# A change to a kernel

A Trainium2 kernel in raw Bass. Each change is traced through the code before it is run; then its result is given, and at the end why.

## The inputs

From the reference program:

~~~python
D_MODEL = 1024
BATCH = 1
SEQ = 256
DEPTH = 2
HEAD_DIM = 64
N_Q_HEADS = 8
N_KV_HEADS = 2
GQA_GROUP = N_Q_HEADS // N_KV_HEADS
WINDOW = 128
ROPE_THETA = 10000.0
RET_HEADS = 4
RET_QK_DIM = 128
RET_V_DIM = 2 * RET_QK_DIM
RET_CHUNK = 128
RET_THETA = 10000.0
D_FF = 4 * D_MODEL
EPS = 1e-6
ATT_Q = N_Q_HEADS * HEAD_DIM
ATT_KV = N_KV_HEADS * HEAD_DIM
RET_QK = RET_HEADS * RET_QK_DIM
RET_V = RET_HEADS * RET_V_DIM
SPLIT_SIZES = (ATT_Q, ATT_KV, ATT_KV, RET_QK, RET_QK, RET_V, RET_V, D_MODEL, D_MODEL)
W_IN = sum(SPLIT_SIZES)
SPLIT_POINTS = tuple(int(v) for v in np.cumsum(SPLIT_SIZES)[:-1])
ATT_WIDTH = D_MODEL // 2
HEAD_DIM_2 = 128
ATT_HEADS = ATT_WIDTH // HEAD_DIM_2
ROT_DIM = HEAD_DIM_2 // 4
ROPE_THETA_2 = 500000.0
MOBA_BLOCK = 256
MOBA_TOPK = 3
Q_CHUNK = 128
POOL_WIDTH = D_MODEL // 2
POOL_WINDOWS = (2, 4, 8, 16)
POOL_GROUPS = len(POOL_WINDOWS)
POOL_GROUP_W = POOL_WIDTH // POOL_GROUPS
EVEN_IN = 4 * ATT_WIDTH + 2 * POOL_WIDTH
S5_STATE = 64
def setup_inputs(seed=0):
    out = dict(first_inputs(seed))
    for name, value in second_inputs(seed + 1).items():
        if name != "x":
            out[name + "_2"] = value
    return out
def setup_inputs(seed=0):
    import zlib
    import numpy as np
    out = dict(_drawn_inputs(seed))
    spreads = {}
    factors = {'o_lam_re_2': 8.0,
     'o_b_re_2': 2.979,
     'o_b_im_2': 3.315,
     'o_c_re_2': 2.919,
     'o_c_im_2': 3.127,
     'o_glu_b_2': 8.0,
     'o_ln_b_2': 8.0}
    for name, (base, spread) in spreads.items():
        noise = np.random.default_rng([zlib.crc32(name.encode()), seed]).standard_normal(out[name].shape)
        drawn = base * np.exp(spread * noise) if base else spread * noise
        out[name] = jnp.asarray(drawn.astype(out[name].dtype))
    for name, factor in factors.items():
        out[name] = (out[name] * factor).astype(out[name].dtype)
    return out
~~~

## The kernel

This version passes the check below. Parts that the changes do not touch are left out, as marked.

~~~python
from contextlib import ExitStack
import concourse.bass as bass
import numpy as np
from concourse import mybir
F32 = mybir.dt.float32
F32R = mybir.dt.float32r
ALU = mybir.AluOpType
ACT = mybir.ActivationFunctionType
AX_X = mybir.AxisListType.X
P = 128
D = 1024
SEQ = 256
DEPTH = 2
T = SEQ // P
KD = D // P
COLS = 512
KP = 4
EPS = 1e-6
FF = 4 * D
F_GROUPS = FF // COLS
ROWS_MOVED = 1 + F_GROUPS
MOVES = 2 + ROWS_MOVED
STORES = 2 * T + ROWS_MOVED
# ... lines 24 to 31 left out
BLOCK = 32
BLOCKS = P // BLOCK
# ... lines 34 to 42 left out
HALF = 4
# ... lines 44 to 60 left out
AKV_WIDTH = 256
# ... lines 62 to 65 left out
PIECE_MLP = PIECE_O + 4
UP_AHEAD = 3
MLP_STEPS = [("up", f) for f in range(UP_AHEAD)]
for f in range(F_GROUPS):
    MLP_STEPS += [("down", f)] + ([("up", f + UP_AHEAD)] if f + UP_AHEAD < F_GROUPS else [])
UP_PIECE = [PIECE_MLP + 2 * MLP_STEPS.index(("up", f)) for f in range(F_GROUPS)]
DOWN_PIECE = [PIECE_MLP + 2 * MLP_STEPS.index(("down", f)) for f in range(F_GROUPS)]
ARENA = 19968
RAW_THIRD = 8192
# ... lines 75 to 81 stand in the diff
USE_UP = USE_O + 2
USES = USE_UP + F_GROUPS
E_PIECE = DEPTH * PIECES
E_OUT_PIECE = E_PIECE + 12
O_PIECE = E_OUT_PIECE + 4
GLU_PIECE = O_PIECE + 10
PW_PIECE = GLU_PIECE + 2
O_OUT_PIECE = PW_PIECE + 1
ALL_PIECES = O_OUT_PIECE + 4
E_USE = DEPTH * USES
# ... lines 92 to 109 left out
SPLIT_RING = 3
# ... lines 111 to 113 left out
PHASES = 2
X_PHASE, MLP_PHASE = range(PHASES)
# ... lines 116 to 137 left out
    before = np.where(part[None, :] > part[:, None], 0.0, NEG)
# ... lines 139 to 150 left out
    at, where = 0, {}
# ... lines 152 to 156 left out
def build_program(nc, ins, consts, where, out):
    ctx = ExitStack()
    with ctx:
        def sb(name, shape, dt=F32):
            return ctx.enter_context(nc.sbuf_tensor(name, shape, dt))
        def sem(name):
            return ctx.enter_context(nc.semaphore(name))
# ... lines 164 to 176 left out
        hT_hi, hT_lo = hT[:, :, 0, :], hT[:, :, 1, :]
# ... lines 178 to 182 left out
        p2_rows = nc.alloc_sbuf_tensor_at("p2_rows", [P, 2, BLOCKS, 2 * 3, BLOCK], F32, offset=uT_at + HALF * P * 4)
# ... lines 184 to 197 left out
        arena = sb("arena", [P, STACK_AT + 4 * HALF * CONV_SPAN])
# ... lines 199 to 263 left out
        h_moved = area(3584, T * BLOCKS, RET_V)
# ... lines 265 to 269 left out
        r_moved = area(5632, T * BLOCKS, 2 * RET_HEADS * BLOCK)
        a_moved = area(15360, T * BLOCKS, A_SLOTS * BLOCK)
        a_rows = area(16896, T, BLOCKS * A_SLOTS * BLOCK)
        r_bounce = nc.dram_tensor("r_bounce", [T * P, 2 * RET_HEADS * RET_QK], F32, kind="Internal").ap()
        a_bounce = nc.dram_tensor("a_bounce", [T * P, BLOCKS * A_SLOTS * BLOCK], F32, kind="Internal").ap()
# ... lines 275 to 289 left out
        m_moved = area(3584, T * BLOCKS, COLS // BLOCKS)
# ... lines 291 to 296 left out
        p_rows = area(16896, BLOCKS, P_SLOTS, BLOCK)
        p_moved = [area(15360 + b * P_SLOTS * P, BLOCKS, P_SLOTS * BLOCK) for b in range(2)]
        p_bounce = [nc.dram_tensor(f"p_bounce{i}", [P, P_SLOTS * P], F32, kind="Internal").ap() for i in range(PAIRS)]
        rg_tanh = z_ga[:, :, 0:512]
        relu_buf = area(16384, 2, 512)
        u_rows = area(18432, T, 512)
        u_moved = area(17408, T * BLOCKS, COLS // BLOCKS)
# ... lines 304 to 317 left out
        qk2_moved = [area(17472, T * BLOCKS, ATT2_HEADS * BLOCK), area(18496, T * BLOCKS, ATT2_HEADS * BLOCK)]
# ... lines 319 to 321 left out
        p2_moved = [h.rearrange("p t d -> p (t d)")[:, i * P_SLOTS * P:(i + 1) * P_SLOTS * P].rearrange("p (u n) -> p u n", u=BLOCKS)
# ... lines 323 to 354 left out
        bank = ctx.enter_context(nc.psum_tensor("bank", [P, 8, 512], F32))
        OUT = [bank[:, 0, :], bank[:, 1, :]]
        PV = [bank[:, b, 0:SEQ] for b in (3, 5, 2, 4)]
        YA_BANKS = [bank[:, i, :] for i in (2, 5)]
        PW_BANKS = [bank[:, 2 + b, :] for b in range(2)]
        POOL_BANKS = (0, 1, 2, 5)
        POOL_OUT = ((0, 2, bank[:, 0:2, :]), (2, 3, bank[:, 2:3, :]), (3, 4, bank[:, 5:6, :]))
        GLU_BANKS = [bank[:, 6 + b, :] for b in range(2)]
        decays = bank[:, 3, 0:S5_TILES]
        TURN = [bank[:, i, :] for i in (3, 4, 6, 7)]
        y_sum = bank[:, 2, SEQ:2 * SEQ]
# ... lines 366 to 371 stand in the diff
        tables_landed = sem("tables_landed")
        vec_landed = sem("vec_landed")
        poolw_landed = sem("poolw_landed")
        g_first_landed = sem("g_first_landed")
        g_mid_landed = sem("g_mid_landed")
        g_last_landed = sem("g_last_landed")
        s5_landed = sem("s5_landed")
# ... lines 379 to 387 left out
        out0_done = sem("out0_done")
        pool_upper = sem("pool_upper")
        out_free = [sem(f"out_free{i}") for i in range(2)]
# ... lines 391 to 449 left out
        up_half = sem("up_half")
        up_hi = sem("up_hi")
        up_lo = sem("up_lo")
# ... lines 453 to 553 left out
        def piece_split(eng, p):
            if p in POOL_PIECES:
                eng.wait_ge(lo_pool_ready, POOL_PIECES.index(p) + 1)
# ... lines 557 to 563 left out
        def rotate_pairs(eng, o, l, t, tmp):
            for g in (RQ, RK):
                eng.wait_ge(out_free[t], l * USES + g + 1)
# ... lines 567 to 584 left out
        def rotate_halves(eng, o, l, t, tmp):
            for g in (AQ, AKV):
                eng.wait_ge(out_free[t], l * USES + g + 1)
# ... lines 588 to 612 left out
        def _(sp):
# ... lines 614 to 647 left out
            def fetch_blocks(dst, src, done):
                for b in range(BLOCKS):
                    at = slice(b * BLOCK, (b + 1) * BLOCK)
                    sp.dma_start(dst[at, :, :], src.rearrange("(u q) (b x) -> b q u x", q=BLOCK, b=BLOCKS)[b]).then_inc(done, 16)
# ... lines 652 to 703 left out
            def store_up(l, g):
                if g == X_ROWS:
                    sp.wait_ge(x_copied, T * (l + 1))
                else:
                    for t in range(T):
                        sp.wait_ge(out_free[t], l * USES + USE_UP + g + 1)
# ... lines 710 to 716 left out
            for l in range(DEPTH):
# ... lines 718 to 731 left out
                for i, (kind, f) in enumerate(MLP_STEPS):
                    if l == DEPTH - 1 and i == 9:
                        for t in range(T):
                            sp.wait_ge(out_free[t], l * USES + USE_UP)
# ... lines 736 to 741 left out
                    for c in range(2):
# ... lines 743 to 746 left out
                        if c == 0 and i >= 4 and MLP_STEPS[i - 4][0] == "up":
                            fetch_up(l, MLP_STEPS[i - 4][1])
# ... lines 749 to 751 left out
                    if i >= 3 and MLP_STEPS[i - 3][0] == "up":
                        store_up(l, MLP_STEPS[i - 3][1])
                fetch_up(l, F_GROUPS - 1)
# ... lines 755 to 820 left out
        def _(pe):
            def piece_ready(p):
                piece_split(pe, p)
            def out_ready(n, t):
                if n > 0:
                    pe.wait_ge(out_free[t], 1 if n == AQ else n)
# ... lines 827 to 858 left out
                    if rows_moving:
                        mm = pe.matmul(dst, a_lo, b_hi, start=False, stop=last_one, skip_group_check=shared)
                    else:
                        mm = pe.matmul(dst, a_hi, b_lo, start=False, stop=last_one, skip_group_check=shared)
                return mm
            def rows_turned(turn, k0):
                def wait(ready):
# ... lines 866 to 872 stand in the diff
                        pe.wait_ge(hi_ready, p + 1)
                    else:
                        piece_ready(p)
                    if rows_ready is not None:
                        pe.wait_ge(cat_lo, rows_ready[i])
                    s = p % SPLIT_RING
                    for t in range(T):
                        if i == 0 and banks_free is None:
                            out_ready(n, t)
                        elif i == t == 0:
# ... lines 883 to 889 stand in the diff
                            last = products_upper(parts, p, i == 0, i == pieces - 1)
                        else:
                            last = products(parts, i == 0, i == pieces - 1, **waits)
                        if t == 0 and i == pieces - 1:
                            last.then_inc(out0_done, 1)
                    last.then_inc(piece_used, 1)
                    if i == 0 and between is not None:
                        between()
            def features_out(n, p0, pieces, in_hi, in_lo, turn=None, after={}):
                assert turn is None
                for i in range(pieces):
# ... lines 901 to 903 left out
                    for j in range(HALF):
# ... lines 905 to 907 left out
                        dst = OUT[j // 2][:, (j % 2) * SEQ:(j % 2 + 1) * SEQ]
                        parts = [(dst, w_hi[:, s, kk, at], w_lo[:, s, kk, at], in_hi[:, i * KP + kk, :],
                                  in_lo[:, i * KP + kk, :], True) for kk in range(KP)]
# ... lines 911 to 921 left out
            def pool_features(n, p0):
                for i in range(2):
# ... lines 924 to 926 left out
                    for j in range(HALF):
                        at = slice(j * P, (j + 1) * P)
                        to = bank[:, POOL_BANKS[j], :]
                        if i == 0 and j < 2:
                            out_ready(n, j)
                        for kk in range(KP):
                            pe.matmul(to, w_hi[:, s, kk, at], hT[:, i * KP + kk, :, :].rearrange("p e t -> p (e t)"),
                                      start=(i == kk == 0), stop=False, skip_group_check=True)
                        if j == 0:
                            piece_ready(p)
                        for kk in range(KP):
                            last = pe.matmul(to[:, 0:SEQ], w_lo[:, s, kk, at], hT_hi[:, i * KP + kk, :], start=False,
                                             stop=(i == 1 and kk == KP - 1), skip_group_check=True)
# ... lines 940 to 942 left out
            def keep_clock(b, n, m):
                for _ in range(n):
                    pe.matmul(bank[:, b, 0:P], m, m, start=True, stop=True)
            def first_group():
                def tile(t):
                    return slice(t * P, (t + 1) * P)
                def part(rows, w, k, t, start=False, stop=False):
                    return pe.matmul(OUT[t], rows[:, k, tile(t)], w[:, k // KP, k % KP, :], start=start, stop=stop)
# ... lines 951 to 953 left out
                def lower_of(k):
                    for t in range(T):
                        part(hT_lo, w_hi, k, t)
# ... lines 957 to 1012 left out
            def second_group():
                for i in range(2):
                    p = 2 + i
                    s = p % SPLIT_RING
                    for t in range(T):
                        at = slice(t * P, (t + 1) * P)
                        for half in range(2):
# ... lines 1020 to 1024 left out
                            for a in (hT_hi, hT_lo):
                                for kk in (2 * half, 2 * half + 1):
                                    pe.matmul(YA_BANKS[t], a[:, i * KP + kk, at], w_hi[:, s, kk, :],
                                              start=(i == kk == 0 and a is hT_hi), stop=False)
                        if t == 0:
                            piece_ready(p)
                        for kk in range(KP):
                            last = pe.matmul(YA_BANKS[t], hT_hi[:, i * KP + kk, at], w_lo[:, s, kk, :],
                                             start=False, stop=(i == 1 and kk == KP - 1))
# ... lines 1034 to 1036 left out
            def turn_rows(src, ready, need, groups=((0,), (1,), (2, 3)), tiles=range(T)):
                for banks in groups:
                    for t in tiles:
                        for i in banks:
# ... lines 1041 to 1048 left out
            def retention_values(t, hd, parts):
                dst = bank[:, RET_BANKS[t][hd // 2], (hd % 2) * RET_V:(hd % 2 + 1) * RET_V]
# ... lines 1051 to 1056 left out
            def window(l, g):
                if g == 5:
                    pe.wait_ge(rT_ready, l + 1)
                    for n in range(T):
                        at = slice(n * P, (n + 1) * P)
                        for hd in range(RET_HEADS):
                            last = pe.matmul(bank[:, 3 + n, hd * P:(hd + 1) * P], rkT[:, hd, at], rqT[:, hd, at],
                                             start=True, stop=True)
                        last.then_inc(s_ret_done, 1)
                if g == 6:
                    pe.wait_ge(s_ret_ready, 2 * l + 1)
                    for hd in range(RET_HEADS):
                        last = pe.matmul(bank[:, 3, hd * P:(hd + 1) * P], rkT[:, hd, 0:P], rqT[:, hd, P:SEQ], start=True, stop=True)
# ... lines 1070 to 1075 left out
                for i in SCORES_IN.get(g, ()):
# ... lines 1077 to 1084 left out
                    for b, rows_e, kv in heads:
                        pe.matmul(bank[:, b, 0:P], aqT[rows_e, i, 0:P], akT[rows_e, kv, 0:P], start=True, stop=True)
                    for b, rows_e, kv in heads:
                        last = pe.matmul(bank[:, b, P:3 * P], aqT[rows_e, i, P:SEQ], akT[rows_e, kv, :],
# ... lines 1089 to 1109 left out
            def mixed_out(l):
                n, p = l * USES + USE_O, l * PIECES + PIECE_O
                def parts(i, t):
                    at, s = slice(t * P, (t + 1) * P), (p + i) % SPLIT_RING
                    return [(OUT[t], hT_hi[:, i * KP + kk, at], hT_lo[:, i * KP + kk, at], w_hi[:, s, kk, :], w_lo[:, s, kk, :], False)
                            for kk in range(KP)]
# ... lines 1116 to 1125 left out
                        for k in (2 * i, 2 * i + 1):
                            c = (k % 2) * SEQ + t * P
                            last = pe.transpose(ROWS_T[i][:, c:c + P], h[:, t, k * P:(k + 1) * P], ident)
                    last.then_inc(mix_turned, 1)
                out_ready(n, 1)
                products(parts(0, 1), True, False).then_inc(piece_used, 1)
                piece_ready(p + 1)
# ... lines 1133 to 1139 stand in the diff
                    for k in (KP + 2 * b, KP + 2 * b + 1):
                        c = (k % 2) * P
                        last = pe.transpose(ROWS_T[2 * t + b][:, c:c + P], x[:, t, k * P:(k + 1) * P], ident)
                    last.then_inc(turned, 1)
            def mixed_last(l):
                n, p = l * USES + USE_O + 1, l * PIECES + PIECE_O + 2
                def parts(i, t):
                    at, s = slice(t * P, (t + 1) * P), (p + i) % SPLIT_RING
                    return [(OUT[t], hT_hi[:, i * KP + kk, at], hT_lo[:, i * KP + kk, at], w_hi[:, s, kk, :], w_lo[:, s, kk, :], False)
                            for kk in range(KP)]
# ... lines 1150 to 1160 left out
            def mlp_first(l):
                n, p, turns = l * USES + USE_UP, l * PIECES + UP_PIECE[0], 4 * (PHASES * l + MLP_PHASE)
                def part(w, a, i, t, first=False, last_one=False, blocks=range(KP)):
                    at, k0, s = slice(t * P, (t + 1) * P), (1 - i) * KP, (p + i) % SPLIT_RING
                    for kk in blocks:
                        last = pe.matmul(OUT[t], a[:, k0 + kk, at], w[:, s, kk, :], start=(first and kk == 0),
                                         stop=(last_one and kk == KP - 1))
                    return last
                for t in range(T):
# ... lines 1170 to 1181 left out
                    last = part(w_hi, hT_lo, 0, t)
                last.then_inc(piece_used, 1)
                pe.wait_ge(hi_ready, p + 2)
                pe.wait_ge(up_hi, l * ROWS_MOVED + 1)
                part(w_hi, hT_hi, 1, 0)
                pe.wait_ge(up_lo, l * ROWS_MOVED + 1)
                part(w_hi, hT_lo, 1, 0)
# ... lines 1189 to 1191 left out
                part(w_hi, hT_lo, 1, 1)
# ... lines 1193 to 1201 left out
            def mlp_last(l):
                f = F_GROUPS - 1
                pe.wait_ge(up_lo, l * ROWS_MOVED + f + 2)
                for t in range(T):
                    at = slice(t * P, (t + 1) * P)
                    for c in range(2):
                        p = l * PIECES + DOWN_PIECE[f] + c
                        piece_ready(p)
                        s = p % SPLIT_RING
                        k0 = (f % 2) * HALF
                        parts = [(ACC[t][c], uT_hi[:, k0 + j, at], uT_lo[:, k0 + j, at], w_hi[:, s, j, :], w_lo[:, s, j, :], False)
# ... lines 1213 to 1219 left out
            def mixer_first(m, n, p):
                s = [(p + i) % SPLIT_RING for i in range(2)]
                at = [slice(t * P, (t + 1) * P) for t in range(T)]
                def part(w, a, i, t, first=False, last_one=False):
                    for k in range(KP):
                        last = pe.matmul(OUT[t], a[:, KP * i + k, at[t]], w[:, s[i], k, :], start=(first and k == 0),
                                         stop=(last_one and k == KP - 1))
                    return last
                for t in range(T):
# ... lines 1229 to 1237 left out
                    last = part(w_hi, hT_lo, 0, t)
# ... lines 1239 to 1243 left out
                    if t == 0:
                        pe.wait_ge(turned_lo, tile_turns(m, t, 1))
                        part(w_hi, hT_lo, 1, t)
# ... lines 1247 to 1250 left out
                part(w_hi, hT_lo, 1, 1, last_one=True).then_inc(piece_used, 1)
            def odd_first(n, p):
                s = [(p + i) % SPLIT_RING for i in range(2)]
                at = [slice(t * P, (t + 1) * P) for t in range(T)]
                def part(w, a, i, t, first=False, last_one=False, blocks=range(KP)):
                    for k in blocks:
                        last = pe.matmul(OUT[t], a[:, KP * i + k, at[t]], w[:, s[i], k, :], start=(first and k == 0),
# ... lines 1258 to 1282 left out
                part(w_hi, hT_lo, 0, 1).then_inc(piece_used, 1)
# ... lines 1284 to 1287 left out
                part(w_hi, hT_lo, 1, 1, last_one=True).then_inc(piece_used, 1)
            def mlp_down(l, f):
                pe.wait_ge(up_lo, l * ROWS_MOVED + f + 2)
                for c in range(2):
# ... lines 1292 to 1294 left out
                    for t in range(T):
                        at = slice(t * P, (t + 1) * P)
                        k0 = (f % 2) * HALF
# ... lines 1298 to 1306 left out
            for l in range(DEPTH):
# ... lines 1308 to 1311 left out
                for g in range(W_IN_GROUPS):
# ... lines 1313 to 1315 left out
                    elif l or g:
                        tokens_out(l * USES + g, l * PIECES + 2 * g, 2, hT_hi, hT_lo,
                                   width=AKV_WIDTH if g == AKV else COLS, turn=PHASES * l + X_PHASE if g == 0 else None)
# ... lines 1319 to 1367 left out
            for t in range(T):
                out_ready(E_OUT_USE + 1, t)
                for i in range(2):
# ... lines 1371 to 1373 left out
                    k0, at = (1 - i) * KP, slice(t * P, (t + 1) * P)
# ... lines 1375 to 1382 left out
            def turn_su():
                pe.wait_ge(s5_mats, 5)
                for b in range(2):
                    for j in (2 * b, 2 * b + 1):
                        for t in range(T):
                            if b == 0 and j == 0:
                                pe.wait_ge(out_free[t], O_USE + SU + 1)
# ... lines 1390 to 1417 left out
            def convolve(j, groups=range(TAP_GROUPS)):
# ... lines 1419 to 1421 left out
                if j % 2 == 0 and groups[0] == 0:
                    pe.wait_ge(out_free[j // 2], O_USE + GD + 1)
# ... lines 1424 to 1457 left out
            def y_rows(kk):
                pe.wait_ge(y_lo, kk + 1)
# ... lines 1460 to 1483 left out
            block_out(PW_PIECE, range(KP), PW_BANKS, hT_hi[:, HALF:KD, :], hT_lo[:, HALF:KD, :], True,
                      lambda kk: pe.wait_ge(cat_lo, 4 + kk // 2 + 1))
            def glu_read():
                for t in range(T):
                    pe.wait_ge(out_free[t], GLU_USE + 2)
            for c in range(2):
                tokens_out(O_OUT_USE + c, O_OUT_PIECE + 2 * c, 2, uT_hi, uT_lo, rows_ready=(4 + 2 + 2, 4 + 2 + 4),
                           banks_free=glu_read if c == 0 else None)
        @block.scalar
        def _(act):
# ... lines 1494 to 1505 left out
            def evacuate(n, dst, func=copy, scale=None, between=None, banks=OUT):
                for t in range(2):
                    if t and between is not None:
                        between()
                    whole(act, n, t)
                    d = dst(t)
                    act.activation(d, banks[t][:, 0:int(np.prod(d.shape[1:]))] if len(d.shape) == 2 else
                                   banks[t].rearrange("p (a b) -> p a b", b=d.shape[2]),
                                   func, scale=1.0 if scale is None else scale(t)).then_inc(out_free[t], 1)
# ... lines 1515 to 1517 left out
            def turn_hi(ph, gain=None, scale=1.0, banks=range(4)):
                for i in banks:
# ... lines 1520 to 1559 left out
            def window(l, g):
# ... lines 1561 to 1570 left out
                if g in (6, 7):
                    t = g - 6
                    act.wait_ge(ret_done, 2 * l + t + 1)
                    for hd in range(RET_HEADS):
                        src = bank[:, RET_BANKS[t][hd // 2], (hd % 2) * RET_V:(hd % 2 + 1) * RET_V]
# ... lines 1576 to 1589 left out
            def group_out(l, g):
                n = l * USES + g
# ... lines 1592 to 1595 left out
                if g == RQ:
                    for t in range(T):
                        if t and l:
                            step(l * PIECES + 2 * g + 1)
                        act.wait_ge(rstd_ready, stat_count(2 * l, t))
                        whole(act, n, t)
                        act.activation(z_ret[:, t, 0:512], OUT[t], copy, scale=full(t)).then_inc(out_free[t], 1)
                    act.wait_ge(half_ready, l + 1)
                elif g == RK:
                    evacuate(n, lambda t: z_ret[:, t, 512:1024], scale=full, banks=OUT if l else YA_BANKS)
# ... lines 1606 to 1609 left out
                elif g in (RV0, RV1):
                    at = slice((g - RV0) * COLS, (g - RV0 + 1) * COLS)
                    for t in range(T):
                        whole(act, n, t)
                        act.activation(z_rv[:, t, at], OUT[t], copy, scale=full(t)).then_inc(out_free[t], 1)
                        act.wait_ge(out_free[t], n + 1)
                        act.activation(rv_hi[:, t, at], z_rv[:, t, at], copy).then_inc(rv_hi_ready, 1)
                elif g in (RG0, RG1):
                    for t in range(T):
                        whole(act, n, t)
                        act.activation(rg_tanh[:, t, :], OUT[t], ACT.Tanh, scale=half(t)).then_inc(tanh_ready, 1)
                elif g in (GA0, GA1):
                    evacuate(n, lambda t: z_ga[:, t, (g - GA0) * COLS:(g - GA0 + 1) * COLS], ACT.Tanh, scale=half)
                else:
                    evacuate(n, lambda t: z_gb[:, t, (g - GB0) * COLS:(g - GB0 + 1) * COLS], ACT.Tanh, scale=half,
                             between=(lambda: step(l * PIECES + 2 * GB0 + 1)) if g == GB0 else None)
            def columns_hi(l, t):
                for b in range(2):
                    act.wait_ge(turned, 4 * (PHASES * l + MLP_PHASE - 1) + 2 * t + b + 1)
                    for k in (KP + 2 * b, KP + 2 * b + 1):
                        c = (k % 2) * P
                        last = act.activation(hT_hi[:, k, t * P:(t + 1) * P], ROWS_T[2 * t + b][:, c:c + P], copy,
# ... lines 1632 to 1641 stand in the diff
                    act.wait_ge(piece_used, l * PIECES + DOWN_PIECE[f - 2] + 2)
                k = (f % 2) * HALF
                act.activation(uT_hi[:, k:k + HALF, :], u_turned, copy).then_inc(up_hi, 1)
            for l in range(DEPTH):
                p = l * PIECES
                if l:
                    turn_hi(PHASES * l + X_PHASE, gain=V_MIX + KD * l)
                    for t in range(T):
# ... lines 1650 to 1675 left out
                for t in range(T):
                    act.wait_ge(out_free[t], l * USES + USE_O + 1)
                    act.activation(u_rows[:, t, :].rearrange("p (b s f) -> p s b f", b=BLOCKS, f=BLOCK),
                                   x[:, t, 0:COLS].rearrange("p (s b f) -> p s b f", b=BLOCKS, f=BLOCK), copy).then_inc(x_copied, 1)
# ... lines 1680 to 1690 left out
                for t in range(T):
                    act.wait_ge(out_free[t], l * USES + USE_O + 2)
                    squares(2 * l + 1, t, 1)
                for i, (kind, f) in enumerate(MLP_STEPS):
                    if i:
                        step(p + PIECE_MLP + 2 * i)
                    if i in TURNED_IN:
                        up_rows_upper(l, TURNED_IN[i])
                    if l < DEPTH - 1 or i < len(MLP_STEPS) - 1:
                        step(p + PIECE_MLP + 2 * i + 1)
                    if kind == "up":
                        up_rows_out(l, f)
                    elif l == DEPTH - 1 and f in (F_GROUPS - 3, F_GROUPS - 2):
                        act.wait_ge(s5_angles, 2)
                        table = (s5_sin, s5_cos)[f - (F_GROUPS - 3)][:, :, :].rearrange("p s t -> p (s t)")
# ... lines 1706 to 1736 left out
            def head_blocks(n, z):
                for t in range(T):
                    whole(act, n, t)
                    act.activation(z[:, t, :].rearrange("p (b h f) -> p h b f", b=BLOCKS, f=BLOCK),
                                   OUT[t].rearrange("p (h b f) -> p h b f", b=BLOCKS, f=BLOCK), copy).then_inc(out_free[t], 1)
# ... lines 1742 to 1751 left out
            for i, (a, b, banks) in enumerate(POOL_OUT):
                if i < 2:
                    whole(act, E_USE + 3, i)
                act.activation(pool_in[:, a:b, POOL_PAD:PW], banks[:, :, 0:SEQ], copy).then_inc(pool_upper, 1)
# ... lines 1756 to 1763 left out
            evacuate(E_USE + 4, lambda t: gate_b[:, 2 * t:2 * t + 2, :], ACT.Silu, between=lambda: step(E_PIECE + 9))
# ... lines 1765 to 1836 left out
            act.activation(conv_out[:, 0:2, :].rearrange("p j t -> p (j t)"), OUT[0], copy).then_inc(conv_taken, 1)
            y_upper(2)
            act.wait_ge(conv_done, 2)
            act.activation(conv_out[:, 2:4, :].rearrange("p j t -> p (j t)"), OUT[1], copy).then_inc(conv_taken, 1)
            y_upper(3)
            def glu_gate():
                for b in range(2):
# ... lines 1844 to 1847 left out
                    last.then_inc(out_free[b], 1)
# ... lines 1849 to 1866 left out
        def _(dve):
# ... lines 1868 to 1951 left out
            def softmax(l, i, between=lambda: None):
# ... lines 1953 to 1956 left out
                for e in range(2):
                    ins_ = dve.scalar_tensor_tensor(out=probs[:, e, :], in0=bank[:, SCORE_BANKS[i][e], 0:384], scalar=float(HEAD) ** -0.5,
# ... lines 1959 to 1970 left out
                between()
# ... lines 1972 to 1976 left out
                for e in range(2):
                    for t in range(T):
                        p_at = probs[:, e, 0:P] if t == 0 else probs[:, e, P:3 * P]
                        to = p_rows[:, :, 3 * e + t:3 * e + 2 * t + 1, :].rearrange("p b s f -> p s b f")
                        last = dve.tensor_scalar(to, p_at.rearrange("p (s b f) -> p s b f", b=BLOCKS, f=BLOCK),
                                                 inv_den[:, e, t:t + 1], None, ALU.mult)
                last.then_inc(probs_ready, 1)
            def turn_probs(l, i):
                n = l * PAIRS + i
                dve.wait_ge(p_blocks, 16 * BLOCKS * (n + 1))
# ... lines 1987 to 1990 left out
            def retention_rows(l, t):
                dve.wait_ge(ret_scale, 2 * l + t + 1)
                dve.wait_ge(out_free[t], l * USES + RG1 + 1)
                for hd in range(RET_HEADS):
                    at = slice(hd * RET_V, (hd + 1) * RET_V)
                    src = bank[:, RET_BANKS[t][hd // 2], (hd % 2) * RET_V:(hd % 2 + 1) * RET_V]
                    last = dve.scalar_tensor_tensor(out=h[:, t, at].rearrange("p (s f) -> p f s", f=BLOCK),
                                                    in0=src.rearrange("p (f s) -> p f s", f=BLOCK), scalar=ret_rstd[:, t, hd:hd + 1],
                                                    in1=z_rg[:, t, at].rearrange("p (f s) -> p f s", f=BLOCK),
# ... lines 2000 to 2017 left out
            def turn_blocks(dst, src, slots):
                return dve.transpose(dst.rearrange("p s (u q) -> p u s q", q=BLOCK), src.rearrange("p u (s f) -> p u s f", s=slots))
            def steps_between(l, part):
                if l == part == 0:
                    step(2 * AQ)
                step(l * PIECES + 2 * AQ + 1 + part)
            def window(l, g):
# ... lines 2025 to 2030 left out
                if g == 3:
                    for t in range(T):
                        rotate_halves(dve, order, l, t, (z_ga, z_gb)[t])
                        if t == 0:
                            step(l * PIECES + 2 * RV0)
                if g == 5:
                    dve.wait_ge(tables_landed, 16)
                    for n in range(T):
                        dve.wait_ge(s_ret_done, 2 * l + n + 1)
                        dve.tensor_tensor(s_ret[:, n, :], bank[:, 3 + n, :], tab("decay"), ALU.mult).then_inc(s_ret_ready, 1)
                    rv_lower(l, 1, 0)
                    s_lower(l, 0)
                if g == 6:
                    dve.wait_ge(s_far_done, l + 1)
                    dve.tensor_tensor(s_far, bank[:, 3, :], tab("decay_far"), ALU.mult).then_inc(s_far_ready, 1)
# ... lines 2046 to 2050 left out
                if SCORES_AT <= g < SCORES_AT + PAIRS:
                    softmax(l, g - SCORES_AT, between=lambda: beside_exp(l, g))
            def gated(c, z, n, t):
                whole(dve, n, t)
                at = slice(c * COLS, (c + 1) * COLS)
                dve.scalar_tensor_tensor(out=z[:, t, at], in0=z[:, t, at], scalar=1.0, in1=OUT[t],
                                         op0=ALU.add, op1=ALU.mult).then_inc(out_free[t], 1)
            def up_rows_square(l, f):
                if f >= 0:
# ... lines 2060 to 2066 stand in the diff
                dve.wait_ge(row_blocks, 16 * BLOCKS * (MOVES * l + 2 + f + 2))
# ... lines 2068 to 2074 stand in the diff
                k = (f % 2) * HALF
                dve.tensor_tensor(uT_lo[:, k:k + HALF, :], u_turned, uT_hi[:, k:k + HALF, :].bitcast(F32), ALU.subtract)                   .then_inc(up_lo, 1)
            def state_angles(part):
                half, stage = divmod(part, 5)
                tiles = range(half * S5_TILES // 2, (half + 1) * S5_TILES // 2)
                at = slice(tiles[0], tiles[-1] + 1)
                sin, cos, tmp = (v[:, at, :].rearrange("p s t -> p (s t)") for v in (s5_sin, s5_cos, s5_tmp))
                order.settle()
# ... lines 2083 to 2124 left out
            for l in range(DEPTH):
                p = l * PIECES
# ... lines 2127 to 2137 left out
                for g in range(W_IN_GROUPS):
# ... lines 2139 to 2144 left out
                    if g == 5:
                        for t in range(T):
                            rv_lower(l, 0, t)
                        dve.wait_ge(r_blocks, 16 * BLOCKS * (l + 1))
                        turn_blocks(rT, r_moved, 2 * RET_HEADS).then_inc(rT_ready, 1)
                    if g == W_IN_GROUPS - 1:
                        dve.wait_ge(row_blocks, 16 * BLOCKS * (MOVES * l + 1))
# ... lines 2152 to 2160 left out
                    if g == SCORES_AT:
                        dve.wait_ge(a_blocks, 16 * T * BLOCKS * (l + 1))
# ... lines 2163 to 2165 left out
                    if g in (RG0, RG1):
                        for t in range(T):
                            dve.wait_ge(tanh_ready, 4 * l + 2 * (g - RG0) + t + 1)
                            dve.scalar_tensor_tensor(out=z_rg[:, t, (g - RG0) * COLS:(g - RG0 + 1) * COLS], in0=rg_tanh[:, t, :],
                                                     scalar=1.0, in1=OUT[t], op0=ALU.add, op1=ALU.mult).then_inc(out_free[t], 1)
# ... lines 2171 to 2176 left out
                def mixed(c):
                    n = l * USES + USE_YA[c]
                    at = slice(c * COLS, (c + 1) * COLS)
                    for t in range(T):
                        gated(c, z_ga, n, t)
                        dve.wait_ge(out_free[t], n + 1)
                        parts = h[:, t, at], z_ga[:, t, at], z_gb[:, t, at]
                        if c == 0:
                            parts = [parts[0].rearrange("p (b s f) -> p b f s", b=BLOCKS, f=BLOCK)] + [
                                v.rearrange("p (b f s) -> p b f s", b=BLOCKS, f=BLOCK) for v in parts[1:]]
# ... lines 2187 to 2190 left out
                for t in range(T):
                    gated(0, z_gb, l * USES + USE_YB[0], t)
# ... lines 2193 to 2198 left out
                dve.wait_ge(row_blocks, 16 * BLOCKS * (MOVES * l + 2))
# ... lines 2200 to 2212 left out
                def add_mixed(c, t):
                    whole(dve, l * USES + USE_O + c, t)
                    at = slice(c * COLS, (c + 1) * COLS)
                    dve.tensor_tensor(x[:, t, at], OUT[t], x[:, t, at], ALU.add).then_inc(out_free[t], 1)
# ... lines 2217 to 2237 left out
                dve.wait_ge(up_hi, l * ROWS_MOVED + 1)
# ... lines 2239 to 2242 left out
                last.then_inc(up_lo, 1)
# ... lines 2244 to 2261 left out
                if l < DEPTH - 1:
                    for c in range(2):
                        step(p + DOWN_PIECE[F_GROUPS - 1] + c)
                        for t in range(T):
                            if t == 0:
                                dve.wait_ge(down0_done, 2 * l + c + 1)
                            else:
                                dve.wait_ge(piece_used, p + DOWN_PIECE[F_GROUPS - 1] + c + 1)
# ... lines 2270 to 2283 left out
            dve.wait_ge(piece_used, p + DOWN_PIECE[F_GROUPS - 1] + 1)
# ... lines 2285 to 2288 left out
            dve.wait_ge(piece_used, p + DOWN_PIECE[F_GROUPS - 1] + 2)
# ... lines 2290 to 2301 left out
            def rotate_second(g, t):
                dve.wait_ge(out_free[t], E_USE + g + 1)
# ... lines 2304 to 2330 left out
            for i, (z, done) in enumerate(((q2T, q2T_ready), (k2T, k2T_ready))):
                dve.wait_ge(rows2_blocks[i], 16 * BLOCKS)
                turn_blocks(z, qk2_moved[i], ATT2_HEADS).then_inc(done, 1)
            step(p + 7)
            for i, (a, b, banks) in enumerate(POOL_OUT):
# ... lines 2336 to 2338 left out
                if i != 1:
                    last.then_inc(out_free[i // 2], 1)
# ... lines 2341 to 2362 left out
            def turn_probs2(i):
                dve.wait_ge(rows2_blocks[i], 16 * BLOCKS * 2)
# ... lines 2365 to 2372 left out
            for b in range(2):
                dve.wait_ge(pool_done, b + 1)
                dve.wait_ge(out_free[b], E_USE + 5)
# ... lines 2376 to 2386 left out
            for b in range(2):
                dve.wait_ge(pv2_done, 2)
                dve.wait_ge(out_free[b], E_USE + 6)
# ... lines 2390 to 2393 left out
            def post_gain(n, i, t, c):
# ... lines 2395 to 2398 left out
                dve.tensor_tensor(h[:, t, at], OUT[t], g_post[i][:, at], ALU.mult).then_inc(out_free[t], 1)
            def post_add(n, use, t, ready):
                dve.wait_ge(rstd_ready, stat_count(n, t))
                dve.wait_ge(out_free[t], use + 2)
# ... lines 2403 to 2460 left out
            def outputs(j):
                dve.wait_ge(y_done, j + 1)
                dve.scalar_tensor_tensor(out=y_sum, in0=su[:, j, :], scalar=vec[:, V_D + j:V_D + j + 1],
                                         in1=bank[:, 2, 0:SEQ], op0=ALU.mult, op1=ALU.add).then_inc(y_ready, 1)
# ... lines 2465 to 2518 left out
            for b in range(2):
# ... lines 2520 to 2524 left out
                last.then_inc(out_free[b], 1)
            step(GLU_PIECE + 1)
            for b in range(2):
                dve.wait_ge(out_free[b], GLU_USE + 2)
# ... lines 2529 to 2532 left out
            for b in range(2):
                whole(dve, PW_USE, b)
                at = slice(2 * b, 2 * b + 2)
                dve.tensor_tensor(cat_tmp[:, HALF + 2 * b:HALF + 2 * b + 2, :].rearrange("p k t -> p (k t)"), PW_BANKS[b],
                                  gate_d[:, at, :].rearrange("p k t -> p (k t)"), ALU.mult).then_inc(out_free[b], 1)
# ... lines 2538 to 2551 left out
            dve.wait_ge(out_free[1], O_OUT_USE + 2)
# ... lines 2553 to 2556 left out
        def _(pool):
# ... lines 2558 to 2582 left out
            def pool_means():
                pool.wait_ge(pool_zero, 1)
                for b in range(2):
                    pool.wait_ge(out_free[b], E_USE + 4)
# ... lines 2587 to 2637 left out
            def gate_conv():
                for b in range(2):
                    pool.wait_ge(out_free[b], O_USE + CB + 1)
# ... lines 2641 to 2686 left out
            pool.wait_ge(out_free[1], E_USE + 2)
# ... lines 2688 to 2725 left out
    parts = [np.asarray(inputs[name]).reshape(-1, P).T for name in PACKED[:9]]
    parts.append(np.broadcast_to(np.asarray(inputs["sinks"]).reshape(1, -1), (P, DEPTH * Q_HEADS)))
    parts.append(np.repeat(np.asarray(inputs["o_log_dt_2"]).reshape(S5_TILES, 2), S5_STATE, axis=1).T)
    return np.ascontiguousarray(np.concatenate(parts, axis=1))
# ... lines 2730 to 2732 left out
    parts = []
# ... lines 2734 to 2737 left out
        parts.append(np.concatenate(blocks, axis=1).reshape(-1))
# ... lines 2739 to 2762 left out
~~~

## The check

Each version is built for the chip and then run in the instruction-level simulator with its race detector on. The run must end, and the outputs must be finite and agree with the reference within bounds. A version can fail by a data race, a semaphore race, a deadlock, NaN or inf, wrong values, a read of memory that it has not written, or a refusal by the build. The simulator fills memory that was never written with NaN and refuses most reads of bytes that still belong to an earlier tile. The race detector takes semaphore waits and drains, with what follows from them, as order. Queue order serves between TensorE's matmuls and transposes, except in the row-tile case below; on another engine it does not order a compute instruction's write after an earlier compute instruction's read, whatever the distance. It also counts as data races, when nothing orders them, two engines on one PSUM bank and 32-partition quadrant, reads included; two matmuls from different row tiles of one tiling mode into one bank and quadrant; and two Pool instructions in which different Q7 cores both read or both write the same 16 partitions, the cores being counted from each operand's start partition. A wait on an engine's compute instruction covers its earlier compute instructions. Most reads of SBUF or PSUM bytes last written under another tensor's name are refused, padding included.

## Change 1, to the kernel above

~~~diff
--- before.py
+++ after.py
@@ -75,7 +75,7 @@
 STACK_AT = 19580
 PIECES = PIECE_MLP + 4 * F_GROUPS
 TURNED_IN = {2: 0, 3: 1, 14: F_GROUPS - 1}
-TURNED_IN.update({MLP_STEPS.index(("up", f)) + 3: f for f in range(2, F_GROUPS - 1)})
+TURNED_IN.update({MLP_STEPS.index(("up", f)) + (3 if f < F_GROUPS - 2 else 2): f for f in range(2, F_GROUPS - 1)})
 USE_YB = (W_IN_GROUPS, W_IN_GROUPS + 2)
 USE_YA = (W_IN_GROUPS + 1, W_IN_GROUPS + 3)
 USE_O = W_IN_GROUPS + 4
@@ -366,6 +366,7 @@
         SU_T = [bank[:, 2 + i, :] for i in range(2)]
         TILE_T = [[bank[:, i, :] for i in (6, 7)], [bank[:, i, :] for i in (3, 4)]]
         ROWS_T = [bank[:, i, :] for i in (6, 7, 3, 4)]
+        UP = [OUT, [bank[:, i, :] for i in (6, 7)]]
         ACC = [[bank[:, 2, :], bank[:, 3, :]], [bank[:, 4, :], bank[:, 5, :]]]
         ident_landed = sem("ident_landed")
         const_landed = sem("const_landed")
@@ -866,7 +867,7 @@
                     return lambda i: pe.wait_ge(ready, 4 * turn + (k0 + i) // 2 + 1) if i % 2 == 0 else None
                 return {"rows_hi": wait(turned_hi), "rows_lo": wait(turned_lo)}
             def tokens_out(n, p0, pieces, in_hi, in_lo, width=COLS, turn=None, halves=(0, 1), rows_ready=None,
-                           banks_free=None, between=None):
+                           banks_free=None, between=None, banks=OUT):
                 for i in range(pieces):
                     p = p0 + i
                     if turn is None:
@@ -883,7 +884,7 @@
                             banks_free()
                         at = slice(t * P, (t + 1) * P)
                         k0 = halves[i] * KP
-                        parts = [(OUT[t][:, 0:width], in_hi[:, k0 + kk, at], in_lo[:, k0 + kk, at],
+                        parts = [(banks[t][:, 0:width], in_hi[:, k0 + kk, at], in_lo[:, k0 + kk, at],
                                   w_hi[:, s, kk, 0:width], w_lo[:, s, kk, 0:width], False) for kk in range(KP)]
                         waits = rows_turned(turn, k0) if turn is not None and t == 0 else {}
                         if turn is None and t == 0:
@@ -1133,7 +1134,11 @@
                 products(parts(1, 0), False, True, rows_hi=turned_half(m_hi), rows_lo=turned_half(m_lo)).then_inc(out0_done, 1)
                 products(parts(1, 1), False, True).then_inc(piece_used, 1)
             def mlp_up(l, f):
-                tokens_out(l * USES + USE_UP + f, l * PIECES + UP_PIECE[f], 2, hT_hi, hT_lo)
+                n = l * USES + USE_UP + f
+                def last_but_one_read():
+                    for t in range(T):
+                        pe.wait_ge(out_free[t], n - 1)
+                tokens_out(n, l * PIECES + UP_PIECE[f], 2, hT_hi, hT_lo, banks_free=last_but_one_read, banks=UP[f % 2])
             def turn_columns(l, t):
                 pe.wait_ge(out_free[t], l * USES + USE_O + 2)
                 for b in range(2):
@@ -1632,10 +1637,10 @@
                                               scale=vec[:, V_MLP + KD * l + k:V_MLP + KD * l + k + 1])
                     last.then_inc(turned_hi, 1)
             def up_rows_out(l, f):
-                act.wait_ge(up_lo, l * ROWS_MOVED + 1 + max(f - 1, 0))
+                act.wait_ge(up_lo, l * ROWS_MOVED + 1 + (f if f == F_GROUPS - 1 else max(f - 1, 0)))
                 for t in range(T):
                     whole(act, l * USES + USE_UP + f, t)
-                    act.activation(relu_buf[:, t, :], OUT[t], ACT.Relu).then_inc(up_half, 1)
+                    act.activation(relu_buf[:, t, :], UP[f % 2][t], ACT.Relu).then_inc(up_half, 1)
             def up_rows_upper(l, f):
                 act.wait_ge(blocks_turned, MOVES * l + 2 + f + 2)
                 if f >= 2:
@@ -2060,7 +2065,7 @@
                     dve.wait_ge(rows_stored, 16 * (STORES * l + 2 * T + f + 1))
                 for t in range(T):
                     dve.wait_ge(up_half, 2 * (l * F_GROUPS + f) + t + 1)
-                    z, u = (v.rearrange("p (s b f) -> p s b f", b=BLOCKS, f=BLOCK) for v in (OUT[t], relu_buf[:, t, :]))
+                    z, u = (v.rearrange("p (s b f) -> p s b f", b=BLOCKS, f=BLOCK) for v in (UP[f % 2][t], relu_buf[:, t, :]))
                     dve.tensor_tensor(u_rows[:, t, :].rearrange("p (b s f) -> p s b f", b=BLOCKS, f=BLOCK), u, z, ALU.mult)\
                        .then_inc(out_free[t], 1)
             def up_rows_turn(l, f):
@@ -2068,7 +2073,7 @@
                 if l or f != X_ROWS:
                     dve.wait_ge(up_lo, l * ROWS_MOVED + f + 1)
                 for t in range(T if f != X_ROWS else 0):
-                    dve.wait_ge(out_free[t], l * USES + USE_UP + min(f + 1, F_GROUPS - 1) + 1)
+                    dve.wait_ge(out_free[t], l * USES + USE_UP + (f + 1 if f < F_GROUPS - 2 else f) + 1)
                 turn_blocks(u_turned, u_moved, HALF).then_inc(blocks_turned, 1)
             def up_rows_lower(l, f):
                 dve.wait_ge(up_hi, l * ROWS_MOVED + f + 2)
~~~

### Trace

1. The hunks in order.
- TURNED_IN: group 6 moves from MLP step 13 to step 12.
- UP: a new name for two bank pairs, banks 0 and 1 (OUT) and banks 6 and 7.
- tokens_out: a `banks` argument, and the matmul destination becomes `banks[t]`.
- mlp_up: out_ready(n, t) gives way to a wait for `out_free[t] >= n - 1`, and the banks become UP[f % 2].
- up_rows_out: the up_lo wait is raised for f = 7, and the ACT read moves to UP[f % 2].
- up_rows_square: the DVE read of z moves to UP[f % 2].
- up_rows_turn: the out_free wait changes for f = 6.

2. MLP_STEPS by hand, with F_GROUPS = 8 and UP_AHEAD = 3: up0 0, up1 1, up2 2, down0 3, up3 4, down1 5, up4 6, down2 7, up5 8, down3 9, up6 10, down4 11, up7 12, down5 13, down6 14, down7 15. TURNED_IN becomes 2:0, 3:1, 5:2, 7:3, 9:4, 11:5, 12:6, 14:7. No key is used twice.

3. Does turning group 6 at step 12 deadlock? On ACT step 12 runs step(24), up_rows_upper(6), step(25), up_rows_out(7). The last waits up_lo for 9l+8, which is group 6's lower part (f+2 = 8). That needs turn 6, which now waits square 6, not square 7. SP stores group 6 at the end of its i = 13 and fetches it at i = 14, two steps past ACT. Step 2 has the same shape: group 0 is fetched at SP i = 4, turned in step 2, and relu 2 waits up_lo 9l+2, which is group 0's lower part. The loop body on DVE is left out, but the order that lets step 2 finish lets step 12 finish too. up_rows_upper(6) also waits for down4, `DOWN_PIECE[f - 2] + 2`; PE runs down4 before up7, and down4 needs group 4, turned at step 9. No cycle is visible.

4. Are banks 6 and 7 free for up1? ROWS_T[0] and ROWS_T[1] are those banks and hold the t = 0 column transposes. Their readers produce hT_hi and hT_lo blocks 4 to 7, which mlp_first multiplies first (k0 = KP for i = 0). The exact turned_lo waits are left out, but up0 consumes what those readers write, and PE runs up1 after up0. At the other end, square 7 reads banks 6 and 7 in DVE order before the DVE adds that produce the next x. ACC uses banks 2 to 5, so the downs do not meet UP. Whether a left-out keep_clock call names bank 6 or 7 in the MLP is not visible.

5. Does double buffering keep each bank pair safe? For up2, n = base+2, so PE waits `out_free >= base+1`: square 0 has finished, and relu 0 precedes it through up_half. For up3 it is square 1; for up7 it is square 5. The call stands at i == t == 0 and waits for both t, so both banks are covered. Matmul output to PSUM in fp32, 512 columns, is one bank each. The accumulation start clears bits only in its own bank, as the Trainium skill's page on PSUM states, so the other pair is untouched. ACT and DVE read the same bank only in sequence through up_half. PSUM closes.

6. out_free as a counter: the MLP increments come from DVE, in queue order, and the use before them is add_mixed, also DVE. No wait can be met by a different increment.

7. The removed wait also ordered SBUF. `relu_buf[:, t, :]` is one buffer per t, not alternated by f. ACT writes it in relu f; DVE reads it in square f as `u`. Formerly PE's up f+1 waited out_free for square f, so relu f+1, which waits whole(), came after it. Now PE waits only square f-1. What orders relu f+1 after square f?
- Relu 2 waits up_lo 9l+2 = group 0 lower. Turn 0 waits out_free base+2, which is square 1. Covered.
- Relu 4 waits up_lo 9l+4 = group 2 lower; turn 2 waits square 3. Covered.
- Relu 6 waits 9l+6 = group 4 lower; turn 4 waits square 5. Covered.
- Relu 7 waits 9l+8 = group 6 lower; turn 6 waits out_free base+7, square 6. Covered.
- Relu 1 waits `1 + max(f - 1, 0)` = 9l+1. That count is the X rows' lower part, not any group's.

8. Follow relu 1 against square 0. The increment to 9l+1 is made before up0 finishes: mlp_first itself does `pe.wait_ge(up_lo, l * ROWS_MOVED + 1)`. Square 0 reads OUT after up0 and relu 0, so it is later than that increment and not covered by it. The other wait is whole(act, base+1, t), on PE's up1. PE's new `pe.wait_ge(out_free[t], n - 1)` has n-1 = base, met by add_mixed of the mixed output. So up1 can finish in banks 6 and 7 while DVE still reads relu_buf for square 0.

9. Could a side path give the order? In ACT's queue between relu 0 and relu 1 stand only step(2) and step(3); up_rows_upper first appears in step 2. SP waits for square 0 in store_up(0), at the end of its i = 3, late for up1's pieces. The remaining path is PE's piece_ready for up1's pieces 2 and 3: if DVE produced one of those lower halves after square 0, PE's wait would cover the square. The step helper and DVE's MLP loop are left out. In evacuate, step(2·GB0+1) runs between tiles, after whole for t = 0 has already needed piece 2·GB0+1, so step prepares a later piece than its argument. ACT at i = 0 runs step(1) ahead of up_rows_out(0), so piece 3 or later is already being split before relu 0. That suggests up1's pieces are ready before square 0; the printed lines show no order.

10. Other buffers: the u_rows wait on rows_stored for group f-1 is unchanged. The turns of groups 0 to 5 keep their square f+1 wait, and group 7 waits base+8 as before. The names UP and last_but_one_read are defined before use, and operand shapes are those of OUT.

11. Weighing: PSUM, counters and the step-12 reorder hold. The weak point is relu 1 writing relu_buf while square 0 may still read it, in the first layer's MLP already: a write after a read across ACT and DVE that no printed wait orders since PE's out_free wait was loosened. A left-out DVE split after square 0 could still order it. The forecast is a data race on relu_buf, with a pass as the main alternative.

Verdict before the run: it fails with a data race (chance of passing: 38 in 100).

### Result

The version failed with a data race.

~~~text
RaceCondition: Single-core race (core 0)
WRITE(arena) without proper synchronization with prior op READ(arena) which is DVE instruction #212, but this WRITE is only synchronized with DVE instructions through #211.
Prior Instruction I-7790 : DVE TensorTensor wait:S[up_half]>=1 out=[dt.float32@arena_set+18432:[[24124, 128], [32, 4], [128, 4], [1, 32]]] in=[dt.float32@arena_set+16384:[[24124, 128], [1, 512]], dt.float32@bank_set:[[4096, 128], [1, 512]]] op=AluOpType.mult  update:S[out_free0]++1
Current Instruction I-6573 : ACT Activation wait:S[out0_done]>=20 out=[dt.float32@arena_set+16384:[[24124, 128], [1, 512]]] in=[dt.float32@bank_set+3072:[[4096, 128], [1, 512]], 0, 1, 0] func=ActivationFunctionType.Relu  update:S[up_half]++1
~~~

## Trying a fix

Step 8 found this. DVE #212 is square 0 for t = 0, reading `relu_buf` at arena offset 16384; the ACT write is relu 1, reading bank 6 (offset 3072) after `out0_done` >= 20. A repair must order each relu after the previous square; area 17408 leaves no second buffer.

~~~diff
--- before.py
+++ after.py
@@ -1641,4 +1641,5 @@
                 for t in range(T):
                     whole(act, l * USES + USE_UP + f, t)
+                    act.wait_ge(out_free[t], l * USES + USE_UP + f)
                     act.activation(relu_buf[:, t, :], UP[f % 2][t], ACT.Relu).then_inc(up_half, 1)
             def up_rows_upper(l, f):
~~~

Square f - 1 raises `out_free[t]` to base + f, so the wait puts every relu after the last read of its `relu_buf` half; f = 0 waits only for `add_mixed`. It also orders the next `up_half` increment behind the earlier square. PE keeps the loosened wait and both bank pairs. The old PE wait implied the same relu order, so a deadlock is unlikely. The risk is a hidden fault around step 12 or banks 6 and 7 in left-out lines. Chance of passing: 77 in 100.

The patched version passed the check.

The run confirms the added wait in the simulator; the patched version was not run on a chip. The wait cures the race and keeps both bank pairs. Relu 1 alone needs it: relus 2 to 7 already had this order through `up_lo`. It takes away the overlap of relu 1 with square 0 on the same tile. The try's "leaves no second buffer" says too much: 17408 shows only that `u_moved` follows directly. Its "must order each relu after the previous square" is too strong as well: a second `relu_buf` elsewhere, alternated by group, could also serve, since up f already waits for square f - 2.

## Why change 1 failed

The rule is the check's: semaphore waits and drains count as order. Before the change, `out_ready(n, t)` held up1 until square 0 was done, and `whole` put relu 1 behind up1, so one PE wait guarded the banks and `relu_buf` alike. The Trainium skill's overview calls unsynced concurrent access to one memory a real hazard: a chip could lose relu data if DVE lags.

The trace in hindsight. The forecast was right. Steps 7 and 8 decided it: of the relus with a square before them in their layer, relu 1 is the only one whose `up_lo` wait, 9l+1, covers none of these squares. Recounted, relus 2 to 6 wait 9l+f, and relu 7 waits 9l+8; through the turns these cover squares 1 to 6. Step 3's freedom from deadlock and step 9's suggestion about pieces rested on the left-out `step` and DVE loop. Step 9's premise, that `step` prepares a later piece than its argument, gives piece 2 or later for step(1), not piece 3. The message settles step 9's doubt: no split gave the order. The patched version settles step 3's doubt and step 4's `keep_clock` doubt for the simulator only.

To carry over. When a wait is loosened, for example because PSUM output is now double-buffered, list every other buffer that the old wait also protected, look for another wait that orders its accesses, and run the first trips, where a lagging count such as `1 + max(f - 1, 0)` can still stand at its first value and cover no earlier trip.
